# A change to a kernel

A Trainium2 kernel in Tile. Each change is traced through the code before it is run; then its result is given, and at the end why.

## The inputs

From the reference program:

~~~python
D_MODEL = 1024
BATCH = 1
SEQ = 512
DEPTH = 2
N_MIXERS = 2
N_HGRN_LAYERS = (DEPTH + 1) // 2
N_ATTN_LAYERS = DEPTH // 2
HGRN_EXPAND = 128
HGRN_HEADS = D_MODEL // HGRN_EXPAND
HGRN_HEAD_K = HGRN_EXPAND
HGRN_HEAD_V = D_MODEL // HGRN_HEADS
HGRN_CHUNK = 32
ATTN_HEAD_DIM = 64
ATTN_HEADS = D_MODEL // (2 * ATTN_HEAD_DIM)
ATTN_BLOCK = 128
ROPE_THETA = 10000.0
MOE_GROUPS = 4
MOE_EXPERTS_PER_GROUP = 8
MOE_EXPERTS = MOE_GROUPS * MOE_EXPERTS_PER_GROUP
MOE_TOP_K = 2
MOE_FF = D_MODEL // 2
MOE_BLOCK = 256
DEEPNORM_ALPHA = (2 * DEPTH) ** 0.25
DEEPNORM_BETA = (8 * DEPTH) ** -0.25
NORM_EPS = 1e-5
kernel_name = "hybrid_hgrn2_diffattn_hmoe_deepnorm"
_drawn_inputs = setup_inputs
def setup_inputs(seed: int = 0) -> dict:
    key = jax.random.key(seed)
    ks = jax.random.split(key, 24)
    D, F, E = D_MODEL, MOE_FF, MOE_EXPERTS
    nrm = lambda k, shape, s: jax.random.normal(k, shape, jnp.float32) * s
    hgrn_w_in = nrm(ks[6], (N_HGRN_LAYERS, D, 4 * D), D ** -0.5)
    hgrn_w_in = hgrn_w_in.at[:, :, 2 * D:3 * D].multiply(DEEPNORM_BETA)
    attn_w_in = nrm(ks[10], (N_ATTN_LAYERS, D, 3 * D), D ** -0.5)
    attn_w_in = attn_w_in.at[:, :, 2 * D:].multiply(DEEPNORM_BETA)
    return {
        "x": nrm(ks[0], (BATCH, SEQ, D), 1.0),
        "c": nrm(ks[1], (BATCH, D), 1.0),
        "ada_w": nrm(ks[2], (DEPTH, D, 6 * D), 0.5 * D ** -0.5),
        "ada_b": nrm(ks[3], (DEPTH, 6 * D), 0.02),
        "ln_g": 1.0 + nrm(ks[4], (DEPTH, 2, D), 0.02),
        "ln_b": nrm(ks[5], (DEPTH, 2, D), 0.02),
        "hgrn_w_in": hgrn_w_in,
        "hgrn_w_out": nrm(ks[7], (N_HGRN_LAYERS, D, D), DEEPNORM_BETA * D ** -0.5),
        "hgrn_lb": nrm(ks[8], (N_HGRN_LAYERS, HGRN_HEADS * HGRN_HEAD_K), 0.5),
        "hgrn_norm_w": 1.0 + nrm(ks[9], (N_HGRN_LAYERS, HGRN_HEAD_V), 0.02),
        "attn_w_in": attn_w_in,
        "attn_w_out": nrm(ks[11], (N_ATTN_LAYERS, D, D), DEEPNORM_BETA * D ** -0.5),
        "attn_lambda": nrm(ks[12], (N_ATTN_LAYERS, 4, ATTN_HEAD_DIM), 0.1),
        "attn_subln_w": 1.0 + nrm(ks[13], (N_ATTN_LAYERS, 2 * ATTN_HEAD_DIM), 0.02),
        "router_g_w": nrm(ks[14], (DEPTH, D, MOE_GROUPS), D ** -0.5),
        "router_g_b": nrm(ks[15], (DEPTH, MOE_GROUPS), 0.01),
        "router_e_w": nrm(ks[16], (DEPTH, D, E), D ** -0.5),
        "router_e_b": nrm(ks[17], (DEPTH, E), 0.01),
        "moe_w1": nrm(ks[18], (DEPTH, E, D, F), D ** -0.5),
        "moe_w3": nrm(ks[19], (DEPTH, E, D, F), D ** -0.5),
        "moe_w2": nrm(ks[20], (DEPTH, E, F, D), DEEPNORM_BETA * F ** -0.5),
    }
def setup_inputs(seed=0):
    import zlib
    import numpy as np
    out = dict(_drawn_inputs(seed))
    spreads = {}
    factors = {'ada_b': 4.767,
     'hgrn_norm_w': 146.846,
     'attn_lambda': 8.0,
     'attn_subln_w': 110.116,
     'router_g_b': 198.155,
     'router_e_b': 168.593}
    for name, (base, spread) in spreads.items():
        noise = np.random.default_rng([zlib.crc32(name.encode()), seed]).standard_normal(out[name].shape)
        drawn = base * np.exp(spread * noise) if base else spread * noise
        out[name] = __import__('jax').numpy.asarray(drawn.astype(out[name].dtype))
    for name, factor in factors.items():
        out[name] = (out[name] * factor).astype(out[name].dtype)
    return out
~~~

## The kernel

This version passes the check below. Parts that the changes do not touch are left out, as marked.

~~~python
import functools
import math
from contextlib import ExitStack
import concourse.bass as bass
import concourse.tile as tile
from concourse import mybir
from concourse._compat import with_exitstack
F32 = mybir.dt.float32
F32R = mybir.dt.float32r
BF16 = mybir.dt.bfloat16
I32 = mybir.dt.int32
U8 = mybir.dt.uint8
AF = mybir.ActivationFunctionType
OP = mybir.AluOpType
AX = mybir.AxisListType
PSUM = bass.MemoryType.PSUM
DRAM = bass.MemoryType.DRAM
D = 1024
S = 512
P = 128
NT = S // P
ND = D // P
FF = 512
NF = FF // P
NE = 32
NG = 4
NI = 39
NIP = 40
BIG = 3.0e38
MAGIC = 12582912.0
ALPHA = 4.0 ** 0.25
EPS = 1e-5
BLOB = (2 * ND * FF + NF * D)
NH = 8
LAMBDA_INIT = 0.8 - 0.6 * math.exp(-0.3)
class Ctx:
    pass
def make_consts(K):
    nc, pool = K.nc, K.consts
    K.ones_f = pool.tile([P, P], F32, name="ones_f")
    nc.vector.memset(K.ones_f, 1.0)
    K.jp = pool.tile([P, P], I32, name="jp")
    nc.gpsimd.iota(K.jp, pattern=[[1, P]], base=0, channel_multiplier=-1)
    K.ident = pool.tile([P, P], F32, name="ident")
    nc.vector.tensor_scalar(K.ident, K.jp, 0.0, None, op0=OP.is_equal)
    K.before = pool.tile([P, P], BF16, name="before")
    nc.vector.tensor_scalar(K.before, K.jp, 0.0, None, op0=OP.is_gt)
    K.ones_b = pool.tile([P, P], BF16, name="ones_b")
    nc.vector.memset(K.ones_b, 1.0)
    K.iota_f = pool.tile([P, P], F32, name="iota_f")
    nc.gpsimd.iota(K.iota_f, pattern=[[1, P]], base=0, channel_multiplier=0,
                   allow_small_or_imprecise_dtypes=True)
    K.iota_p = pool.tile([P, 1], F32, name="iota_p")
    nc.gpsimd.iota(K.iota_p, pattern=[[0, 1]], base=0, channel_multiplier=1,
                   allow_small_or_imprecise_dtypes=True)
    K.desc = pool.tile([P, NE], F32, name="desc")
    nc.gpsimd.iota(K.desc, pattern=[[-1, NE]], base=NE, channel_multiplier=0,
                   allow_small_or_imprecise_dtypes=True)
    K.tokm = pool.tile([P, 2, NT], F32, name="tokm")
    nc.gpsimd.iota(K.tokm, pattern=[[0, 2], [P, NT]], base=-1024, channel_multiplier=1,
                   allow_small_or_imprecise_dtypes=True)
    K.asgm = pool.tile([P, 2, NT], F32, name="asgm")
    nc.gpsimd.iota(K.asgm, pattern=[[1, 2], [2 * P, NT]], base=-4096, channel_multiplier=2,
                   allow_small_or_imprecise_dtypes=True)
def rsqrt(K, pool, out, v, n, table=False):
    nc = K.nc
    t = pool.tile([P, n], F32, name="rs_t", bufs=2)
# ... lines 68 to 74 left out
    for _ in range(1 if table else 3):
# ... lines 76 to 82 left out
def load_table(K, func):
    K.nc.scalar.activation(K.dummy[:, 1:2], K.dummy[:, 0:1], func)
def weave(main, *others):
    due = [0.0] * len(others)
    for _ in main:
        for i, (g, rate) in enumerate(others):
            due[i] += rate
            while due[i] >= 1.0:
                due[i] -= 1.0
                if next(g, "end") == "end":
                    due[i] = -1e9
def drain(*gens):
    for g in gens:
        for _ in g:
            pass
def alternate(*gens):
    live = list(gens)
    while live:
        for g in list(live):
            if next(g, "end") == "end":
                live.remove(g)
            else:
                yield
def chain(*gens):
    for g in gens:
        yield from g
class Stream:
    def __init__(self, K, blocks, hi=None, lo=None):
        self.K, self.todo, self.ready = K, [(b, j) for b in blocks for j in range(4)], []
        self.hi, self.lo = hi, lo
    def ahead(self, n):
        while len(self.ready) < n and self.todo:
            K, nc = self.K, self.K.nc
            blk, j = self.todo.pop(0)
            raw = K.stage.tile([P, 1024], F32, name="raw", bufs=12)
            nc.sync.dma_start(raw, blk[:, j * 1024:(j + 1) * 1024])
            if self.hi is None:
                hi = K.wp.tile([P, 2, 512], F32R, name="w_hi", bufs=4)
                lo = K.wp.tile([P, 2, 512], F32R, name="w_lo", bufs=4)
            else:
                hi, lo = self.hi[:, 2 * j:2 * j + 2, :], self.lo[:, 2 * j:2 * j + 2, :]
            raw2 = raw.rearrange("p (k n) -> p k n", k=2)
            nc.scalar.activation(hi, raw2, AF.Copy)
            K.lo_eng.tensor_tensor(lo, raw2, hi.bitcast(F32), OP.subtract)
            self.ready.append((hi, lo))
    def take(self):
        self.ahead(3)
        return self.ready.pop(0)
def wout(K, l):
    hi, lo = (K.wp.tile([P, ND, 512], F32R, name=n) for n in ("hh", "hl"))
    K.wout = [Stream(K, [K.w_out[l][0]], hi, lo), Stream(K, [K.w_out[l][1]])]
    for w in K.wout:
        for n in range(1, 5):
            K.lo_eng = K.nc.vector if n % 2 else K.nc.gpsimd
            w.ahead(n)
            yield
    K.lo_eng = K.nc.vector
def proj(K, st, psum, hh, hl, rows, done):
    nc = K.nc
    ps = [psum.tile([P, 512], F32, name=f"pj{i}") for i in range(4)]
    for j in range(4):
        hi, lo = st.take()
        for kk in range(2):
            k = 2 * j + kk
            for i in range(4):
                c = slice(i * P, (i + 1) * P)
                for n, (h, w) in enumerate(((hh, hi), (hl, hi), (hh, lo))):
                    b, e = (k == 0 and n == 0), (k == ND - 1 and n == 2)
                    if rows:
                        nc.tensor.matmul(ps[i], h[:, k, c], w[:, kk, :], start=b, stop=e)
                    else:
                        nc.tensor.matmul(ps[i], w[:, kk, c], h[:, k, :], start=b, stop=e)
                if i == 1 and K.later and k % 2:
                    K.later.pop(0)()
                if i % 2:
                    yield
    for i in range(4):
        done(i, ps[i])
    yield
def proj_rows(K, st, psum, hh, hl, done):
    nc = K.nc
    st.ahead(4)
    W = [st.ready.pop(0) for _ in range(4)]
    yield
    for t in range(NT):
        ps = psum.tile([P, 512], F32, name=f"pj{t}")
        c = slice(t * P, (t + 1) * P)
        for k in range(ND):
            hi, lo = W[k // 2]
            for n, (h, w) in enumerate(((hh, hi), (hl, hi), (hh, lo))):
                nc.tensor.matmul(ps, h[:, k, c], w[:, k % 2, :], start=(k == 0 and n == 0),
                                 stop=(k == ND - 1 and n == 2))
        yield
        done(t, ps)
def ada_half(K, l, s, pool):
    nc = K.nc
    acc = K.ap.tile([P, 512], F32, name="ada_acc", bufs=2)
    for j in range(4):
        w = K.stage.tile([P, 1024], F32, name="raw", bufs=12)
        nc.sync.dma_start(w, K.ada_w[l, s, :, j * 1024:(j + 1) * 1024])
        for i in range(2):
            k = 2 * j + i
            wk, c = w[:, i * 512:(i + 1) * 512], K.cond[:, k:k + 1]
            if pool:
                nc.scalar.activation(wk if k else acc, wk, AF.Copy, scale=c)
                if k:
                    nc.gpsimd.tensor_tensor(acc, acc, wk, OP.add)
            elif k:
                nc.vector.scalar_tensor_tensor(acc, wk, c, acc, op0=OP.mult, op1=OP.add)
            else:
                nc.vector.tensor_scalar(acc, wk, c, None, op0=OP.mult)
        if j < 3:
            yield
    return acc
def ada_cols_end(K, psum, tag, acc, l, v, h, out, plus):
    nc = K.nc
    s = 2 * v + h
    ps = psum.tile([P, 512], F32, name=tag)
    for c in range(4):
        nc.tensor.matmul(ps[:, c:c + 1], acc[:, c * P:(c + 1) * P], K.ones_f[:, 0:1], start=True, stop=True)
    nc.vector.scalar_tensor_tensor(out[:, 4 * h:4 * h + 4], ps[:, 0:4], plus,
                                   K.ada_bT[l][:, 4 * s:4 * s + 4], op0=OP.add, op1=OP.add)
def ada_cols_pe(K, psum, tag, l, v, h, out, plus):
    nc = K.nc
    s = 2 * v + h
    ps = psum.tile([P, 512], F32, name=tag)
    for j in range(4):
        w = K.stage.tile([P, 1024], F32, name="raw", bufs=12)
        nc.sync.dma_start(w, K.ada_w[l, s, :, j * 1024:(j + 1) * 1024])
        for i in range(2):
            k = 2 * j + i
            nc.tensor.matmul(ps[0:1, :], K.cond[:, k:k + 1], w[:, i * 512:(i + 1) * 512],
                             start=(k == 0), stop=(k == ND - 1))
        yield
    r = K.ap.tile([1, 512], F32, name="ada_b", bufs=2)
    nc.scalar.activation(r, ps[0:1, :], AF.Copy)
    ps = psum.tile([P, 512], F32, name=tag)
    for c in range(4):
        nc.tensor.matmul(ps[:, c:c + 1], r[:, c * P:(c + 1) * P], K.ones_f[0:1, 0:1], start=True, stop=True)
    nc.vector.scalar_tensor_tensor(out[:, 4 * h:4 * h + 4], ps[:, 0:4], plus,
                                   K.ada_bT[l][:, 4 * s:4 * s + 4], op0=OP.add, op1=OP.add)
    yield
def ada_row_end(K, psum, tag, acc, l, v, h, plus):
    nc = K.nc
    s = 2 * v + h
    b = K.ap.tile([1, 512], F32, name="ada_b", bufs=2)
    nc.sync.dma_start(b, K.ada_b[l:l + 1, s * 512:(s + 1) * 512])
    ps = psum.tile([P, 512], F32, name=tag)
    nc.tensor.matmul(ps[0:1, :], K.ones_f[:, 0:1], acc, start=True, stop=True)
    nc.vector.scalar_tensor_tensor(b, ps[0:1, :], plus, b, op0=OP.add, op1=OP.add)
    nc.gpsimd.dma_start(K.mod[l][v:v + 1, h * 512:(h + 1) * 512], b)
def ada(K, psum, tag, parts):
    last = None
    for i, (l, v, h, plus, out) in enumerate(parts):
        acc = yield from ada_half(K, l, 2 * v + h, i % 2)
        yield
        if last:
            last()
            yield
        if out is None:
            last = functools.partial(ada_row_end, K, psum, tag, acc, l, v, h, plus)
        else:
            last = functools.partial(ada_cols_end, K, psum, tag, acc, l, v, h, out, plus)
    last()
    yield
def hgrn(K, pool, psum, st, hh, hl, o):
    nc = K.nc
    lbv = pool.tile([P, 8 * 4], F32, name="lbv")
    nc.sync.dma_start(lbv[:, 0:8], K.hgrn_lb)
    e, r, lb, oml = (lbv[:, 8 * i:8 * i + 8] for i in range(4))
    z = pool.tile([P, 8], F32, name="lbz")
    nw = pool.tile([P, P], F32, name="nw")
    nc.sync.dma_start(nw, K.hgrn_norm.to_broadcast([P, P]))
    masks = pool.tile([P, 8, P], U8, name="masks")
    Ad = [pool.tile([P, 4, P], F32, name=f"Ad{i}") for i in range(2)]
    for a in Ad:
        nc.gpsimd.memset(a, 0.0)
    ss = pool.tile([P, NH, NT], F32, name="ss")
    rs = pool.tile([P, NH, NT], F32, name="rs")
    v = [pool.tile([P, NT, 512], F32, name=f"v{i}") for i in range(2)]
    qfk = {}
    def consts():
        nc.vector.tensor_tensor(z, e, e, OP.subtract)
        nc.scalar.activation(z, z, AF.Exp)
        nc.vector.reciprocal(r, z)
        nc.vector.tensor_tensor(z, z, r, OP.mult)
        nc.vector.tensor_tensor(lb, z, z, OP.subtract)
        nc.vector.tensor_scalar(oml, lb, -1.0, 1.0, op0=OP.mult, op1=OP.add)
        tmp = pool.tile([P, 512], F32, name="ada_acc", bufs=2).bitcast(I32)
        it, ip, xs, gt = (tmp[:, i * P:(i + 1) * P] for i in range(4))
        nc.gpsimd.iota(it, pattern=[[1, P]], base=0, channel_multiplier=0)
        nc.gpsimd.iota(ip, pattern=[[0, P]], base=0, channel_multiplier=1)
        nc.vector.tensor_tensor(xs, it, ip, OP.bitwise_xor)
        nc.vector.tensor_tensor(gt, it, ip, OP.is_gt)
        nc.vector.tensor_tensor(xs, xs, gt, OP.mult)
        for i in range(7):
            m = 1 << i
            nc.vector.tensor_scalar(gt, xs, float(2 * m), None, op0=OP.is_lt)
            nc.vector.scalar_tensor_tensor(masks[:, i, :], xs, float(m), gt, op0=OP.is_ge, op1=OP.mult)
        nc.vector.tensor_tensor(masks[:, 7, :], it, ip, OP.is_equal)
    def q_done(half):
        def f(i, ps):
            t = pool.tile([P, S], F32, name="q", bufs=6)
            nc.scalar.activation(t, ps, AF.Copy)
            qfk[4 * half + i] = [t]
        return f
    def z_done(half):
        def g(i, ps):
            h = 4 * half + i
            f = pool.tile([P, S], F32, name="f", bufs=4)
            k = pool.tile([P, S], F32, name="k", bufs=4)
            nc.scalar.activation(f, ps, AF.Sigmoid)
            nc.scalar.activation(k, ps, AF.Sigmoid, scale=-1.0)
            nc.vector.scalar_tensor_tensor(f, k, lb[:, h:h + 1], f, op0=OP.mult, op1=OP.add)
            nc.gpsimd.tensor_scalar(k, k, oml[:, h:h + 1], None, op0=OP.mult)
            qfk[h] += [f, k]
        return g
    def v_done(half):
        def g(t, ps):
            nc.scalar.activation(v[half][:, t, :], ps, AF.Copy)
        return g
    def scan(h):
        q, f, k = qfk[h]
        A = Ad[h % 2]
        def scores():
            return psum.tile([P, 4, P], F32, name="sc", bufs=2)
        sc = scores()
        for b in range(4):
            c = slice(b * P, (b + 1) * P)
            nc.tensor.matmul(sc[:, b, :], k[:, c], q[:, c], start=True, stop=True)
        nc.vector.tensor_tensor(q, q, f, OP.mult)
        nc.vector.copy_predicated(A, masks[:, 7, None, :].to_broadcast([P, 4, P]), sc)
        yield
        F = f
        Ao = pool.tile([P, 6, P], F32, name="Ao", bufs=2)
        for i in range(9):
# ... lines 319 to 321 left out
            if i < 7:
                n = P // (2 * m)
                qv = q.rearrange("p (b n w m) -> p b n w m", b=4, n=n, w=2)
                for b in range(4):
                    nc.tensor.matmul(sc[:, b, 0:64], k[:, b * P:(b + 1) * P], qv[:, b, :, 1, :],
                                     start=True, stop=True)
            elif i == 7:
                for b in range(2):
                    nc.tensor.matmul(sc[:, b, :], k[:, 2 * b * P:(2 * b + 1) * P],
                                     q[:, (2 * b + 1) * P:(2 * b + 2) * P], start=True, stop=True)
            else:
                for s in range(2):
                    nc.tensor.matmul(sc[:, 2 * s:2 * s + 2, :], k[:, s * P:(s + 1) * P], q[:, 2 * P:4 * P],
                                     start=True, stop=True)
            if i < 8:
                Fv = F.rearrange("p (b w) -> p b w", w=2)
                qw = q.rearrange("p (b w m) -> p b w m", b=nb, w=2)
                kw = k.rearrange("p (b w m) -> p b w m", b=nb, w=2)
                nc.vector.tensor_tensor(qw[:, :, 1, :], qw[:, :, 1, :],
                                        Fv[:, :, 0:1].to_broadcast([P, nb, m]), OP.mult)
                nc.vector.tensor_tensor(kw[:, :, 0, :], kw[:, :, 0, :],
                                        Fv[:, :, 1:2].to_broadcast([P, nb, m]), OP.mult)
                if i < 7:
                    F2 = pool.tile([P, nb], F32, name=f"F{i}", bufs=2)
                    nc.vector.tensor_tensor(F2, Fv[:, :, 0], Fv[:, :, 1], OP.mult)
                    F = F2
            if i < 7:
                mk = masks[:, i, :].rearrange("p (n w m) -> p n w m", n=n, w=2)[:, None, :, 1, :]
                ov = A.rearrange("p b (n w m) -> p b n w m", n=n, w=2)[:, :, :, 1, :]
                nc.vector.copy_predicated(ov, mk.to_broadcast([P, 4, n, m]),
                                          sc[:, :, 0:64].rearrange("p b (n m) -> p b n m", n=n))
            elif i == 7:
                nc.scalar.activation(Ao[:, 0:2, :], sc[:, 0:2, :], AF.Copy)
            else:
                nc.scalar.activation(Ao[:, 2:6, :], sc, AF.Copy)
            yield
        off = {(0, 1): 0, (2, 3): 1, (0, 2): 2, (0, 3): 3, (1, 2): 4, (1, 3): 5}
        po = psum.tile([P, NT, P], F32, name="po")
        vh, vc = v[h // 4], slice((h % 4) * P, (h % 4 + 1) * P)
        for t in range(NT):
            for s in range(t + 1):
                a = A[:, t, :] if s == t else Ao[:, off[s, t], :]
                nc.tensor.matmul(po[:, t, :], a, vh[:, s, vc], start=(s == 0), stop=(s == t))
        nc.vector.tensor_copy(o[:, :, h * P:(h + 1) * P], po)
        sq = pool.tile([P, P], F32, name="sq")
        for t in range(NT):
            nc.scalar.activation(sq, po[:, t, :], AF.Square, accum_out=ss[:, h, t:t + 1])
        yield
    def scans(half):
        for p in range(2):
            h = 4 * half + 2 * p
            yield from alternate(scan(h), scan(h + 1))
    gs = {}
    def g_done(half):
        def f(t, ps):
            g = v[0][:, t, :].rearrange("p (h v) -> p h v", h=4)
            pv = ps.rearrange("p (h v) -> p h v", h=4)
            nc.scalar.activation(g, pv, AF.Sigmoid)
            nc.vector.tensor_tensor(g, g, pv, OP.mult)
            nc.gpsimd.tensor_tensor(g, g, nw[:, None, :].to_broadcast([P, 4, P]), OP.mult)
            gs[half, t] = g
        return f
    def finish(h0, n, table=False):
        hs = slice(h0, h0 + n)
        sv, rv = (x[:, hs, :].rearrange("p h t -> p (h t)") for x in (ss, rs))
        nc.vector.tensor_scalar(sv, sv, 1.0 / P, EPS, op0=OP.mult, op1=OP.add)
        rsqrt(K, pool, rv, sv, n * NT, table)
        yield
        for t in range(NT):
            for h in range(h0, h0 + n):
                c = slice(h * P, (h + 1) * P)
                nc.vector.scalar_tensor_tensor(o[:, t, c], o[:, t, c], rs[:, h, t:t + 1],
                                               gs[h // 4, t][:, h % 4, :], op0=OP.mult, op1=OP.mult)
            yield
    def block(rows, done):
        return proj(K, st, psum, hh, hl, rows, done)
    mod = ada(K, psum, "ada", [(0, i, h, float(i == 4), None) for i in (2, 4, 3, 5) for h in range(2)]
              + [(1, i, h, float(i), K.h1s[1] if i else K.h1b[1]) for i in (0, 1) for h in range(2)])
    b0 = block(False, q_done(0))
    yield b0
    consts()
    attn_consts(K)
    weave(chain(b0, block(False, z_done(0)), block(True, v_done(0))), (mod, 0.75))
    s0 = scans(0)
    weave(chain(block(True, v_done(1)), block(False, q_done(1)), block(False, z_done(1))), (s0, 0.93), (mod, 0.4))
    drain(s0)
    s1 = scans(1)
    weave(block(True, g_done(0)), (s1, 1.25), (mod, 0.5))
    f0 = finish(0, 4)
    weave(block(True, g_done(1)), (s1, 1.25), (f0, 0.4), (mod, 0.5))
    drain(f0, mod)
    f1, w = finish(4, 2), wout(K, 0)
    weave(s1, (w, 0.6), (f1, 0.5))
    load_table(K, AF.Sqrt)
    drain(w, f1, finish(6, 2, True))
def attn_consts(K):
    nc, pool = K.nc, K.consts
    lp, pr = (K.ap.tile([P, 512], F32, name="ada_acc", bufs=2)[:, 0:256].rearrange("p (a b) -> p a b", a=4)
              for _ in range(2))
    nc.sync.dma_start(lp.rearrange("p a b -> p (a b)"), K.attn_lambda.to_broadcast([P, 256]))
    nc.vector.tensor_tensor(pr[:, 0:2, :], lp[:, 0:4:2, :], lp[:, 1:4:2, :], OP.mult)
    ls = pool.tile([P, 2], F32, name="ls")
    nc.vector.tensor_reduce(ls, pr[:, 0:2, :], AX.X, OP.add)
    nc.scalar.activation(ls, ls, AF.Exp)
    nlam = pool.tile([P, 1], F32, name="nlam")
    nc.vector.tensor_scalar(nlam, ls[:, 0:1], LAMBDA_INIT, None, op0=OP.add)
    nc.vector.tensor_tensor(nlam, ls[:, 1:2], nlam, OP.subtract)
    wn = pool.tile([P, P], F32, name="wn")
    nc.sync.dma_start(wn, K.attn_subln.to_broadcast([P, P]))
    nc.vector.tensor_scalar(wn, wn, 1.0 - LAMBDA_INIT, None, op0=OP.mult)
    cos = pool.tile([P, NT, 32], F32, name="cos")
    sin = pool.tile([P, NT, 32], F32, name="sin")
    nc.sync.dma_start(cos, K.rope[0])
    nc.sync.dma_start(sin, K.rope[1])
    ident_b = pool.tile([P, P], BF16, name="ident_b")
    nc.vector.tensor_copy(ident_b, K.ident)
    causal = pool.tile([P, P], BF16, name="causal")
    nc.vector.tensor_scalar(causal, K.jp, 0.0, -1e30, op0=OP.is_gt, op1=OP.mult)
    K.attn = nlam, wn, cos, sin, ident_b, causal
def attention(K, pool, psum, st, hh, hl, o):
    nc = K.nc
    nlam, wn, cos, sin, ident_b, causal = K.attn
    ss = pool.tile([P, NH, NT], F32, name="ss")
    rs = pool.tile([P, NH, NT], F32, name="rs")
    v = [pool.tile([P, NT, 512], F32, name=f"v{i}") for i in range(2)]
    T = {}
    def qk_done(name, half):
        def f(t, ps):
            if t == 0:
                T[name, half] = pool.tile([P, 4, S], F32, name=name, bufs=2)
            dst = T[name, half]
            pv = ps.rearrange("p (m w d) -> p m w d", m=8, w=2)
            tt = K.stage.tile([P, 1024], F32, name="raw", bufs=12)
            ta, tb = (tt[:, 512 * j:512 * j + 512].rearrange("p (m w d) -> p m w d", m=8, w=2) for j in range(2))
            for w in range(2):
                nc.vector.tensor_tensor(ta[:, :, w, :], pv[:, :, w, :],
                                        cos[:, t, None, :].to_broadcast([P, 8, 32]), OP.mult)
                nc.vector.tensor_tensor(tb[:, :, w, :], pv[:, :, 1 - w, :],
                                        sin[:, t, None, :].to_broadcast([P, 8, 32]), OP.mult)
                nc.gpsimd.tensor_tensor(ta[:, :, w, :], ta[:, :, w, :], tb[:, :, w, :],
                                        OP.add if w else OP.subtract)
            tf = tt[:, 0:512]
            def turn():
                tr = psum.tile([P, 4, P], F32, name="tr")
                for h in range(4):
                    nc.tensor.transpose(tr[:, h, :], tf[:, h * P:(h + 1) * P], K.ident)
                nc.scalar.activation(dst[:, :, t * P:(t + 1) * P], tr, AF.Copy)
            K.later.append(turn)
        return f
    def v_done(half):
        def f(t, ps):
            nc.scalar.activation(v[half][:, t, :], ps, AF.Copy)
        return f
    def heads(half, tags):
        qT, kT = T["qT", half], T["kT", half]
        units = [(4 * half + h, t) for h in range(4) for t in range(NT)]
        U = {}
        def score(u):
            h, t = units[u]
            n = (t + 1) * P
            sc = []
            for m in range(2):
                r = slice(64 * m, 64 * m + 64)
                x = psum.tile([P, S], F32, name=tags[(2 * u + m) % len(tags)])
                nc.tensor.matmul(x[:, 0:n], qT[r, h % 4, t * P:n], kT[r, h % 4, 0:n], start=True, stop=False)
                nc.tensor.matmul(x[:, t * P:n], ident_b, causal, start=False, stop=True)
                sc.append(x)
            U[u] = (h, t, n, sc)
        def probs(u):
            h, t, n, sc = U[u]
            z = pool.tile([P, 10], F32, name="st", bufs=4)
            mx, nm, l, c, cc = (z[:, 2 * j:2 * j + 2] for j in range(5))
            p = K.stage.tile([P, 1024], F32, name="raw", bufs=12).rearrange("p (m n) -> p m n", m=2)
            for m in range(2):
                nc.vector.tensor_reduce(mx[:, m:m + 1], sc[m][:, 0:n], AX.X, OP.max)
            nc.vector.tensor_scalar(nm, mx, -0.125, None, op0=OP.mult)
            for m in range(2):
                nc.scalar.activation(p[:, m, 0:n], sc[m][:, 0:n], AF.Exp, bias=nm[:, m:m + 1], scale=0.125,
                                     accum_out=l[:, m:m + 1])
            U[u] = (h, t, n, p, l, c, cc)
        def mix(u):
            h, t, n, p, l, c, cc = U[u]
            nc.vector.reciprocal(c, l)
            nc.vector.scalar_tensor_tensor(cc[:, 0:1], c[:, 1:2], nlam, l[:, 0:1], op0=OP.mult, op1=OP.mult)
            nc.vector.scalar_tensor_tensor(p[:, 0, 0:n], p[:, 1, 0:n], cc[:, 0:1], p[:, 0, 0:n],
                                           op0=OP.mult, op1=OP.add)
            tr = psum.tile([P, 4, P], F32, name="tr")
            for s in range(t + 1):
                nc.tensor.transpose(tr[:, s, :], p[:, 0, s * P:(s + 1) * P], K.ident)
            aT = pool.tile([P, 4, P], F32, name="aT", bufs=2)
            nc.scalar.activation(aT[:, 0:t + 1, :], tr[:, 0:t + 1, :], AF.Copy)
            U[u] = (h, t, c, aT)
        def av(u):
            h, t, c, aT = U.pop(u)
            po = psum.tile([P, S], F32, name="po")
            for s in range(t + 1):
                nc.tensor.matmul(po[:, 0:P], aT[:, s, :], v[half][:, s, (h % 4) * P:(h % 4 + 1) * P],
                                 start=(s == 0), stop=(s == t))
            nc.scalar.activation(o[:, t, h * P:(h + 1) * P], po[:, 0:P], AF.Copy, scale=c[:, 0:1])
            sq = pool.tile([P, P], F32, name="sq")
            nc.scalar.activation(sq, po[:, 0:P], AF.Square, scale=c[:, 0:1], accum_out=ss[:, h, t:t + 1])
        for u in range(len(units) + 2):
# ... lines 524 to 529 left out
            if 0 <= u - 2:
                av(u - 2)
            yield
    def finish(h0, n, table=False):
        hs = slice(h0, h0 + n)
        sv, rv = (x[:, hs, :].rearrange("p h t -> p (h t)") for x in (ss, rs))
        nc.vector.tensor_scalar(sv, sv, 1.0 / P, EPS, op0=OP.mult, op1=OP.add)
        rsqrt(K, pool, rv, sv, n * NT, table)
        yield
        for t in range(NT):
            for h in range(h0, h0 + n):
                c = slice(h * P, (h + 1) * P)
                nc.vector.scalar_tensor_tensor(o[:, t, c], o[:, t, c], rs[:, h, t:t + 1], wn,
                                               op0=OP.mult, op1=OP.mult)
            yield
    def block(done):
        return proj(K, st, psum, hh, hl, True, done)
    mod = ada(K, psum, "po", [(1, i, h, float(i == 4), None) for i in (2, 4, 3, 5) for h in range(2)])
    K.scratch = Ctx()
    K.scratch.lng, K.scratch.lnb = (v[1].rearrange("p t n -> p (t n)")[:, j * D:(j + 1) * D] for j in range(2))
    yield proj_rows(K, st, psum, hh, hl, qk_done("qT", 0))
    weave(chain(block(qk_done("kT", 0)), block(v_done(0))), (mod, 0.6), (K.rows, 0.3))
    drain(K.rows)
    s0 = heads(0, ["sc0", "sc1"])
    weave(chain(block(qk_done("qT", 1)), block(qk_done("kT", 1)), block(v_done(1))), (s0, 0.4), (mod, 0.6))
    drain(s0)
    drain(mod)
    s1 = heads(1, ["sc0", "sc1", "pj0", "pj1", "pj2", "pj3"])
    f0, f1, w = finish(0, 4), finish(4, 2), wout(K, 1)
    weave((next(s1) for _ in range(11)), (w, 0.5), (f0, 0.5))
    weave(s1, (w, 0.5), (f0, 0.5), (f1, 0.7))
    load_table(K, AF.Sqrt)
    drain(w, f0, f1, finish(6, 2, True))
def row_bcast(K, pool, name, src, t=None):
    t = pool.tile([P, D], F32, name=name) if t is None else t
    K.nc.sync.dma_start(t, src.to_broadcast([P, D]))
    return t
def norm_stats(K, pool, r):
    nc = K.nc
    bs = pool.tile([P, 2, 6], F32, name="bs", bufs=2)
    for h in range(2):
        nc.vector.bn_stats(bs[:, h, :], r[:, h * 512:(h + 1) * 512])
    mv = pool.tile([P, 4], F32, name="mv", bufs=2)
    nc.vector.bn_aggr(mv[:, 0:2], bs.rearrange("p a b -> p (a b)"))
    nc.vector.tensor_scalar(mv[:, 1:2], mv[:, 1:2], EPS, None, op0=OP.add)
    rsqrt(K, pool, mv[:, 2:3], mv[:, 1:2], 1, True)
    return mv
def mix_out(K, l, o, xsrc, ln_g, ln_b, wr, br, lg, h2d, xd):
    nc, tc = K.nc, K.tc
    with tc.tile_pool(name=f"mo{l}", bufs=1) as pool, tc.tile_pool(name=f"mop{l}", bufs=1, space=PSUM) as psum:
        g1, A1, B1 = (row_bcast(K, pool, n, K.mod[l][i:i + 1, :]) for n, i in (("g1", 2), ("A1", 4), ("B1", 3)))
        lng = row_bcast(K, pool, "lng", ln_g[l, 0:1, :])
        lnb = row_bcast(K, pool, "lnb", ln_b[l, 0:1, :])
        h2 = K.stage.tile([P, D], F32, name="raw", bufs=12)
# ... lines 584 to 586 left out
        lg_ps = psum.tile([P, NT, 64], F32, name="lg_ps")
        O, H = {}, {}
        def transposes(t):
            oh = pool.tile([P, ND, P], F32R, name="oh", bufs=2)
            ol = pool.tile([P, ND, P], F32R, name="ol", bufs=2)
            for half in range(2):
                tp = psum.tile([P, 4, P], F32, name="otp", bufs=2)
                for j in range(4):
                    k = half * 4 + j
                    nc.tensor.transpose(tp[:, j, :], o[:, t, k * P:(k + 1) * P], K.ident)
                c = slice(half * 4, half * 4 + 4)
                nc.scalar.activation(oh[:, c, :], tp, AF.Copy)
                nc.vector.tensor_tensor(ol[:, c, :], tp, oh[:, c, :].bitcast(F32), OP.subtract)
            O[t] = (oh, ol)
        def product(t):
            oh, ol = O.pop(t)
            xt, r = (K.stage.tile([P, D], F32, name="raw", bufs=12) for _ in range(2))
            nc.sync.dma_start(xt, xsrc[t * P:(t + 1) * P, :])
            for h in range(2):
                y = psum.tile([P, 512], F32, name=f"oy{h}")
                W = K.wout[h].ready
                for k in range(ND):
                    hi, lo = W[k // 2]
                    for n, (x, w) in enumerate(((oh, hi), (ol, hi), (oh, lo))):
                        nc.tensor.matmul(y, x[:, k, :], w[:, k % 2, :], start=(k == 0 and n == 0),
                                         stop=(k == ND - 1 and n == 2))
                c = slice(h * 512, (h + 1) * 512)
                nc.vector.tensor_tensor(r[:, c], y, g1[:, c], OP.mult)
                nc.vector.scalar_tensor_tensor(r[:, c], xt[:, c], ALPHA, r[:, c], op0=OP.mult, op1=OP.add)
            return r, xt
        def norm(t, r, xt):
            mv = norm_stats(K, pool, r)
            h2 = K.stage.tile([P, D], F32, name="raw", bufs=12)
# ... lines 620 to 630 left out
        def logits(t):
            h2 = H.pop(t)
            hT = pool.tile([P, ND, P], F32, name="hT")
            for half in range(2):
                tp = psum.tile([P, 4, P], F32, name="otp", bufs=2)
# ... lines 636 to 642 left out
            lt = psum.tile([36, P], F32, name="lt")
            for k in range(ND):
                nc.tensor.matmul(lt, wr[:, k, :], hT[:, k, :], start=(k == 0), stop=(k == ND - 1))
            ls = pool.tile([36, P], F32, name="lsb", bufs=2)
# ... lines 647 to 659 left out
class MoeOut:
    def __init__(self, K, pool, y2d, xd, g2):
        self.K, self.pool = K, pool
# ... lines 663 to 665 left out
        for t in range(NT):
            yv = y2d[t * 2 * P:(t + 1) * 2 * P, :].rearrange("(p k) d -> p k d", k=2)
            y = [K.stage.tile([P, D], F32, name="raw", bufs=12) for _ in range(2)]
# ... lines 669 to 676 left out
    def load(self, t, xd):
        self.x[t] = self.K.stage.tile([P, D], F32, name="raw", bufs=12)
        self.K.nc.sync.dma_start(self.x[t], xd[t * P:(t + 1) * P, :])
    def rows(self, t):
        y = self.y[t]
        self.K.nc.vector.scalar_tensor_tensor(y, self.x[t], ALPHA, y, op0=OP.mult, op1=OP.add)
        return y, norm_stats(self.K, self.pool, y)
def moe_route(K, T, l, lg, mp, yp, rp, early, fill):
    nc = K.nc
    def tile_(shape, name, dt=F32, tag=None):
        return mp.tile(shape, dt, name=name, tag=tag or f"r_{name}")
    G = lg[:, :, 0:NG]
    S1 = [P, NT]
    rt_ps = rp.tile([P, 512], F32, name="rt_ps")
# ... lines 691 to 694 left out
    def onehot(src, n, m, eq, cand, cm, out):
        nc.vector.tensor_reduce(m, src, AX.X, OP.max)
        nc.vector.tensor_tensor(eq, src, m[:, :, None].to_broadcast([P, NT, n]), OP.is_equal)
        nc.vector.tensor_tensor(cand, eq, K.desc[:, None, NE - n:].to_broadcast([P, NT, n]), OP.mult)
        nc.vector.tensor_reduce(cm, cand, AX.X, OP.max)
        nc.vector.tensor_tensor(out, cand, cm[:, :, None].to_broadcast([P, NT, n]), OP.is_equal)
# ... lines 701 to 708 left out
    M = tile_([P, 2, NT, NE], "M")
# ... lines 710 to 715 left out
    for t in range(NT):
        nc.tensor.matmul(cnt_ps, K.ones_b, M12[:, t, :], start=(t == 0), stop=(t == NT - 1))
    nc.tensor.matmul(rc_ps, K.before, M12, start=True, stop=False)
    for t in range(1, NT):
        nc.tensor.matmul(rc_ps[:, t:, :], K.ones_b, M12[:, 0:NT - t, :], start=False, stop=(t == NT - 1))
    nbv, ibase = tile_([P, NE], "nbv"), tile_([P, NE], "ibase")
    cs = [tile_([P, 16 + NE], f"cs{i}") for i in range(2)]
# ... lines 723 to 748 left out
    nc.vector.tensor_reduce(tt[:, 2:3], sc[3], AX.X, OP.add)
    nc.tensor.matmul(tt_ps, tt, K.ident[:, 0:NIP + 8], start=True, stop=True)
    nc.vector.tensor_copy(T.tab, tt_ps)
    nc.vector.tensor_copy(T.n, iend[0:1, NE - 1:NE])
# ... lines 753 to 769 left out
    NA = 2 * NT
    slot, item = tile_([P, NA], "slot"), tile_([P, NA], "item")
# ... lines 772 to 777 left out
    A = tile_([P, NA, NIP], "A")
# ... lines 779 to 781 left out
    B = yp.tile([P, D], F32, name="B", tag="yo0").rearrange("p (a n) -> p a n", a=NA)
# ... lines 783 to 785 left out
    AFD = yp.tile([P, D], F32, name="AFD", tag="yo1")[:, 0:NA * 3 * NIP]
    AFD = AFD.rearrange("p (a f i) -> p a f i", a=NA, f=3)
    def field(i, f):
        nc.vector.tensor_tensor(AFD[:, :, i, :], A,
                                f.rearrange("p k t -> p (k t)")[:, :, None].to_broadcast([P, NA, NIP]), OP.mult)
# ... lines 791 to 801 left out
def moe(K, l, lg, h2d, y2d, blob):
    nc, tc = K.nc, K.tc
    NC1, NCH = 8, 12
    T = Ctx()
    with tc.tile_pool(name=f"my{l}", bufs=1) as yp, tc.tile_pool(name=f"mx{l}", bufs=1) as mp, \
            tc.tile_pool(name=f"mxp{l}", bufs=1, space=PSUM) as pp:
        T.tab = mp.tile([4, NIP + 8], I32, name="tab")
        T.first = mp.tile([1, 1], I32, name="first")
        T.n = mp.tile([1, 1], I32, name="nitems")
        T.idx_t = mp.tile([P, NIP], I32, name="idx_t")
        T.idx_a = mp.tile([P, NIP], I32, name="idx_a")
        T.w = mp.tile([P, NIP], F32, name="w_it")
        raw = [K.stage.tile([P, 1024], F32, name="raw", bufs=12) for j in range(NCH)]
        wh = [mp.tile([P, 1024], F32R, name=f"wh{j}") for j in range(NCH)]
        wl = [mp.tile([P, 1024], F32R, name=f"wl{j}") for j in range(NCH)]
        xg = [mp.tile([P, D], F32, name=f"xg{j}") for j in range(2)]
        for x in xg:
            nc.gpsimd.memset(x, 0.0)
        cur = mp.tile([P, 1], I32, name="cur")
        xh = [mp.tile([P, ND, P], F32R, name=f"xh{j}") for j in range(2)]
        xl = [mp.tile([P, ND, P], F32R, name=f"xl{j}") for j in range(2)]
        s = mp.tile([P, FF], F32, name="s")
        g = mp.tile([P, FF], F32, name="g")
        gh = mp.tile([P, NF, P], F32R, name="gh")
        gl = mp.tile([P, NF, P], F32R, name="gl")
        tp = [pp.tile([P, 4, P], F32, name=f"tp{j}") for j in range(2)]
        a1 = pp.tile([P, FF], F32, name="a1")
        a3 = pp.tile([P, FF], F32, name="a3")
        pg = pp.tile([P, NF, P], F32, name="pg")
        y = [pp.tile([P, 512], F32, name=f"y{h}") for h in range(2)]
        def load(r, i, hi):
            return nc.sync.value_load(T.tab[r:r + 1, i:i + 1], min_val=0, max_val=hi)
        def fetch(e, more, chunks):
            for j in chunks:
                src = blob[bass.ds(e, 1), :, j * 1024:(j + 1) * 1024].rearrange("o p n -> (o p) n")
                if more is None:
                    nc.sync.dma_start(raw[j], src)
                else:
                    nc.sync.dma_start(raw[j], src, cond=(more == 1))
        def split(chunks, lo=None):
            for j in chunks:
                nc.scalar.activation(wh[j], raw[j], AF.Copy)
                (lo or nc.vector).tensor_tensor(wl[j], raw[j], wh[j].bitcast(F32), OP.subtract)
        def gather(i):
            nc.gpsimd.indirect_dma_start(
                out=xg[i % 2], out_offset=None, in_=h2d,
                in_offset=bass.IndirectOffsetOnAxis(ap=T.idx_t[:, i:i + 1], axis=0),
                bounds_check=S - 1, oob_is_err=False)
        def prep(i):
            for half in range(2):
                for j in range(4):
                    k = half * 4 + j
                    nc.tensor.transpose(tp[half][:, j, :], xg[i % 2][:, k * P:(k + 1) * P], K.ident)
                c = slice(half * 4, half * 4 + 4)
                h = xh[i % 2][:, c, :]
                nc.scalar.activation(h, tp[half], AF.Copy)
                nc.vector.tensor_tensor(xl[i % 2][:, c, :], tp[half], h.bitcast(F32), OP.subtract)
        def hidden(i):
            th, tl = xh[i % 2], xl[i % 2]
            for k in range(ND):
                for n, (x, w) in enumerate(((th, wh), (th, wl), (tl, wh))):
                    st, sp = (k == 0 and n == 0), (k == ND - 1 and n == 2)
                    nc.tensor.matmul(a1, x[:, k, :], w[k][:, 0:FF], start=st, stop=sp)
                    nc.tensor.matmul(a3, x[:, k, :], w[k][:, FF:2 * FF], start=st, stop=sp)
        def gate(i):
            nc.scalar.activation(s, a1, AF.Silu)
            nc.vector.scalar_tensor_tensor(g, s, T.w[:, i:i + 1], a3, op0=OP.mult, op1=OP.mult)
        def gate_t():
            for c in range(NF):
                nc.tensor.transpose(pg[:, c, :], g[:, c * P:(c + 1) * P], K.ident)
            nc.scalar.activation(gh, pg, AF.Copy)
            nc.vector.tensor_tensor(gl, pg, gh.bitcast(F32), OP.subtract)
        def down():
            for c in range(NF):
                j = NC1 + c
                for n, (x, w) in enumerate(((gh, wh), (gh, wl), (gl, wh))):
                    st, sp = (c == 0 and n == 0), (c == NF - 1 and n == 2)
                    for h in range(2):
                        nc.tensor.matmul(y[h], x[:, c, :], w[j][:, h * 512:(h + 1) * 512], start=st, stop=sp)
        def put(i, idx):
            o = yo[i % 2]
            nc.scalar.activation(o[:, 0:512], y[0], AF.Copy)
            nc.vector.tensor_copy(o[:, 512:1024], y[1])
            nc.gpsimd.indirect_dma_start(
                out=y2d, out_offset=bass.IndirectOffsetOnAxis(ap=idx, axis=0),
                in_=o, in_offset=None, bounds_check=2 * S - 1, oob_is_err=False)
        first, second = range(0, NC1), range(NC1, NCH)
        def early():
            fetch(load(0, 0, NE - 1), None, range(0, 5))
        moe_route(K, T, l, lg, mp, yp, pp, early, lambda: split(range(0, 3)))
        yo = [yp.tile([P, D], F32, name=f"yo{j}") for j in range(2)]
# ... lines 893 to 939 left out
def kernel_body(ctx, tc, x, cT, ada_w, ada_b, ada_bT, ln_g, ln_b, ln_gT, ln_bT, hgrn_w_in, hgrn_w_out,
# ... lines 941 to 944 left out
    K = Ctx()
    K.nc, K.tc = nc, tc
    K.ada_w, K.ada_b = ada_w, ada_b
    K.hgrn_lb, K.hgrn_norm = hgrn_lb, hgrn_norm
    K.attn_lambda, K.attn_subln, K.rope = attn_lambda, attn_subln, rope
    K.w_out = [hgrn_w_out, attn_w_out]
    K.later = []
    K.lo_eng = nc.vector
    K.consts = ctx.enter_context(tc.tile_pool(name="consts", bufs=1))
    K.stage = ctx.enter_context(tc.tile_pool(name="stage", bufs=1))
    dram = ctx.enter_context(tc.tile_pool(name="dram", bufs=1, space=DRAM))
    c = K.consts.tile([P, ND], F32, name="c")
    nc.sync.dma_start(c, cT)
    K.ada_bT = [K.consts.tile([P, 48], F32, name=f"ada_bT{l}") for l in range(2)]
    for l in range(2):
        nc.sync.dma_start(K.ada_bT[l], ada_bT[l])
    K.dummy = K.consts.tile([P, 2], F32, name="dummy")
    nc.vector.memset(K.dummy, 0.0)
    make_consts(K)
    K.cond = K.consts.tile([P, ND], F32, name="cond")
    nc.scalar.activation(K.cond, c, AF.Sigmoid)
    nc.vector.tensor_tensor(K.cond, K.cond, c, OP.mult)
    wr = [K.consts.tile([P, ND, 36], F32, name="wr") for l in range(2)]
    br = [K.consts.tile([P, 36], F32, name="br") for l in range(2)]
    K.h1s = [K.consts.tile([P, ND], F32, name=f"h1s{l}") for l in range(2)]
    K.h1b = [K.consts.tile([P, ND], F32, name=f"h1b{l}") for l in range(2)]
    g2 = [K.consts.tile([P, D], F32, name="g2") for l in range(2)]
    gT = K.consts.tile([P, 2, ND], F32, name="gT")
    nc.sync.dma_start(gT[:, 0, :], ln_gT)
    nc.sync.dma_start(gT[:, 1, :], ln_bT)
    lg = [K.consts.tile([P, NT, 36], F32, name="lg") for l in range(2)]
    K.mod = [dram.tile([6, D], F32, name=f"mod{l}") for l in range(2)]
    xd = [dram.tile([S, D], F32, name=f"xd{l}") for l in range(2)]
    x1d = dram.tile([S, D], F32, name="x1d")
    h2d = [dram.tile([S, D], F32, name=f"h2d{l}") for l in range(2)]
    y2d = [dram.tile([2 * S, D], F32, name=f"y2d{l}") for l in range(2)]
    def fill0(psum, st, hh, hl, o, b0):
        a, b = K.h1s[0], K.h1b[0]
        def turn(k):
            tp = psum.tile([P, S], F32, name="sc", bufs=2)
            for t in range(NT):
                nc.tensor.transpose(tp[:, t * P:(t + 1) * P], o[:, t, k * P:(k + 1) * P], K.ident)
            h = K.ap.tile([P, S], F32, name="ada_acc", bufs=2)
            nc.scalar.activation(h, tp, AF.Identity, bias=b[:, k:k + 1], scale=a[:, k:k + 1])
            nc.scalar.activation(hh[:, k, :], h, AF.Copy)
            nc.vector.tensor_tensor(hl[:, k, :], h, hh[:, k, :].bitcast(F32), OP.subtract)
        for half in range(2):
# ... lines 992 to 996 left out
            for k in range(4 * half, 4 * half + 4):
                turn(k)
                if half == 0 and k:
                    next(b0), next(b0)
            yield
    def fill1(psum, st, hh, hl, o, b0):
        with tc.tile_pool(name="xin1", bufs=1) as xp:
# ... lines 1004 to 1010 left out
            R = {}
            def rows(t):
                R[t], mv = out.rows(t)
                nc.vector.scalar_tensor_tensor(mv[:, 3:4], mv[:, 0:1], -1.0, mv[:, 2:3], op0=OP.mult, op1=OP.mult)
                R[t] = R[t], mv
            def norm(t):
                r, mv = R.pop(t)
                nc.scalar.activation(o[:, t, :], r, AF.Identity, bias=mv[:, 3:4], scale=mv[:, 2:3])
            def turn(t):
                c = slice(t * P, (t + 1) * P)
                for half in range(2):
                    tp = psum.tile([P, 4, P], F32, name=f"sc{half}")
                    h = K.ap.tile([P, 4, P], F32, name="aT", bufs=2)
# ... lines 1024 to 1034 left out
            norm(0)
            next(b0)
            for t in range(NT):
                if t + 1 < NT:
                    rows(t + 1)
                turn(t)
                next(b0)
                if t + 1 < NT:
                    norm(t + 1)
            drain(b0)
        lng = row_bcast(K, None, None, ln_g[0, 1:2, :], K.scratch.lng)
        lnb = row_bcast(K, None, None, ln_b[0, 1:2, :], K.scratch.lnb)
        def rows():
            for t in range(NT):
                x1 = K.stage.tile([P, D], F32, name="raw", bufs=12)
                nc.gpsimd.tensor_tensor(x1, o[:, t, :], lng, OP.mult)
                yield
                nc.gpsimd.tensor_tensor(x1, x1, lnb, OP.add)
                nc.gpsimd.dma_start(x1d[t * P:(t + 1) * P, :], x1)
                yield
        K.rows = rows()
    blocks = [[hgrn_w_in[i] for i in (0, 2, 4, 5, 1, 3, 6, 7)], [attn_w_in[i] for i in (0, 2, 4, 1, 3, 5)]]
    def layer(l):
        with tc.tile_pool(name=f"lp{l}", bufs=1) as lp, tc.tile_pool(name=f"wp{l}", bufs=1) as wp:
            K.wp = wp
            o = lp.tile([P, NT, D], F32, name="o")
            st = Stream(K, blocks[l])
            hh = wp.tile([P, ND, S], F32R, name="hh")
            hl = wp.tile([P, ND, S], F32R, name="hl")
            with tc.tile_pool(name=f"mix{l}", bufs=1) as pool, \
                    tc.tile_pool(name=f"mixp{l}", bufs=1, space=PSUM) as psum:
                K.ap = pool
                g = (attention if l else hgrn)(K, pool, psum, st, hh, hl, o)
                b0 = next(g)
                if l:
                    fill1(psum, st, hh, hl, o, b0)
                else:
                    drain(fill0(psum, st, hh, hl, o, b0))
                nc.sync.dma_start(wr[l], router_w[l])
                nc.sync.dma_start(br[l], router_b[l:l + 1, :].to_broadcast([P, 36]))
                drain(g)
                row_bcast(K, None, None, K.mod[l][5:6, :], g2[l])
            mix_out(K, l, o, x1d if l else x, ln_g, ln_b, wr[l], br[l], lg[l], h2d[l], xd[l])
        moe(K, l, lg[l], h2d[l], y2d[l], blob[l])
    layer(0)
    layer(1)
    with tc.tile_pool(name="fin", bufs=1) as fp:
# ... lines 1082 to 1093 left out
    def cols(w, n):
        return np.ascontiguousarray(
            w.reshape(ND, P, n, 512).transpose(2, 1, 0, 3).reshape(n, P, ND * 512))
# ... lines 1097 to 1129 left out
def kernel(**inputs):
    import numpy as _np
    import concourse.bacc as _bacc
    import concourse.tile as _tile
    from concourse import mybir as _mybir
    from concourse.bass_utils import run_bass_kernel_spmd as _run
    nc = _bacc.Bacc("TRN2", target_bir_lowering=False, num_devices=1)
    arrays, args = {}, []
    for name, a in _arrange(inputs).items():
        arrays[f"in_{name}_dram"] = a
        args.append(nc.dram_tensor(f"in_{name}_dram", a.shape, _mybir.dt.from_np(a.dtype), kind="ExternalInput").ap())
    dt = _mybir.dt.from_np(_np.dtype("float32"))
    args.append(nc.dram_tensor("out_0_dram", (S, D), dt, kind="ExternalOutput").ap())
# ... lines 1143 to 1147 left out
~~~

## The check

Each version is built for the chip and then run in the instruction-level simulator with its race detector on. The run must end, and the outputs must be finite and agree with the reference within bounds. A version can fail by a data race, a semaphore race, a deadlock, NaN or inf, wrong values, a read of memory that it has not written, or a refusal by the build. The simulator fills memory that was never written with NaN and refuses most reads of bytes that still belong to an earlier tile. Tile gives a tile its slot at its first write; tiles of one tag take their slots in the order in which the code first writes them, while other ready work may be reordered; a deadlock over slots is found when the kernel is built. The race detector takes semaphore waits and drains, with what follows from them, as order. Queue order serves between TensorE's matmuls and transposes, except in the row-tile case below; on another engine it does not order a compute instruction's write after an earlier compute instruction's read, whatever the distance. It also counts as data races, when nothing orders them, two engines on one PSUM bank and 32-partition quadrant, reads included; two matmuls from different row tiles of one tiling mode into one bank and quadrant; and two Pool instructions in which different Q7 cores both read or both write the same 16 partitions, the cores being counted from each operand's start partition. A wait on an engine's compute instruction covers its earlier compute instructions. Most reads of SBUF or PSUM bytes last written under another tensor's name are refused, padding included.

## Change 1, to the kernel above

~~~diff
--- before.py
+++ after.py
@@ -234,7 +234,7 @@
 def ada(K, psum, tag, parts):
     last = None
     for i, (l, v, h, plus, out) in enumerate(parts):
-        acc = yield from ada_half(K, l, 2 * v + h, i % 2)
+        acc = yield from ada_half(K, l, 2 * v + h, l == 0 and i % 2)
         yield
         if last:
             last()
@@ -398,10 +398,10 @@
     mod = ada(K, psum, "ada", [(0, i, h, float(i == 4), None) for i in (2, 4, 3, 5) for h in range(2)]
               + [(1, i, h, float(i), K.h1s[1] if i else K.h1b[1]) for i in (0, 1) for h in range(2)])
     b0 = block(False, q_done(0))
+    consts()
     yield b0
-    consts()
+    weave(chain(b0, block(False, z_done(0)), block(True, v_done(0))), (mod, 0.75))
     attn_consts(K)
-    weave(chain(b0, block(False, z_done(0)), block(True, v_done(0))), (mod, 0.75))
     s0 = scans(0)
     weave(chain(block(True, v_done(1)), block(False, q_done(1)), block(False, z_done(1))), (s0, 0.93), (mod, 0.4))
     drain(s0)
@@ -416,8 +416,8 @@
     drain(w, f1, finish(6, 2, True))
 def attn_consts(K):
     nc, pool = K.nc, K.consts
-    lp, pr = (K.ap.tile([P, 512], F32, name="ada_acc", bufs=2)[:, 0:256].rearrange("p (a b) -> p a b", a=4)
-              for _ in range(2))
+    t = K.stage.tile([P, 1024], F32, name="raw", bufs=12)
+    lp, pr = (t[:, i * 256:i * 256 + 256].rearrange("p (a b) -> p a b", a=4) for i in range(2))
     nc.sync.dma_start(lp.rearrange("p a b -> p (a b)"), K.attn_lambda.to_broadcast([P, 256]))
     nc.vector.tensor_tensor(pr[:, 0:2, :], lp[:, 0:4:2, :], lp[:, 1:4:2, :], OP.mult)
     ls = pool.tile([P, 2], F32, name="ls")
~~~

### Trace

1. The hunks in order.
- `ada`: the `pool` flag of `ada_half` becomes `l == 0 and i % 2`. For layer-1 parts with odd `i`, the work on `acc` (tag `ada_acc`, bufs=2) and `wk` (tag `raw`) changes engine.
- `hgrn`: `consts()` moves ahead of `yield b0`, so ahead of `fill0`. It touches `tmp` (tag `ada_acc`), `masks`, `lbv`, `z`.
- `hgrn`: `attn_consts(K)` moves behind the first `weave`. It touches the `K.consts` tiles and `lp`, `pr`.
- `attn_consts`: `lp`, `pr` become columns 0:256 and 256:512 of one `raw` tile (bufs=12).

2. First hunk, engines. In `hgrn`'s list, parts 0 to 7 have l=0 and keep `i % 2`. Parts 8 to 11 and all eight parts in `attention` get False. With False, k=0 runs `nc.vector.tensor_scalar(acc, wk, c, None, op0=OP.mult)`, which writes all of [128, 512]. Then k=1..7 run `scalar_tensor_tensor(acc, wk, c, acc, ...)`. The result is the sum over k of wk·c, which the ScalarE and GpSimd branch also forms. All operands are fp32 SBUF starting at partition 0, so both tensor inputs share a quadrant. `acc` is written in full before its first read.

3. First hunk, slots. Does the engine change close a cycle on `ada_acc`? Part i writes `acc`(i), then `last()` issues the matmul that reads `acc`(i−1), and only then does part i+1 begin. Part 2 needs the slot of part 0, whose reader was traced at the end of part 1. Part 11 needs the slot of part 9, read at the end of part 10. Every releasing reader precedes the write that waits for it, on any engine. The `raw` tile `w` is now only read, and its readers follow its DMA directly.

4. Second hunk. What does `consts()` read? `e` is `lbv[:, 0:8]`, loaded by `nc.sync.dma_start(lbv[:, 0:8], K.hgrn_lb)` at the top of `hgrn`, before the call. `r`, `lb`, `oml` and `z` are written before use inside `consts`. `it` and `ip` come from the two iotas, and `xs` and `gt` from VectorE. Nothing from `fill0` is needed. The two iotas only write, each from partition 0, so the same Q7 core serves the same partitions.

5. Does `tmp` block `fill0`? `tmp` now takes the first `ada_acc` slot, and `turn(0)`'s `h` is first written after it. A later tile of that tag may need `tmp` released. The last reader is `nc.vector.tensor_tensor(masks[:, 7, :], it, ip, OP.is_equal)`, which depends only on the iotas. Part of `fill0` is left out (lines 992 to 996), and what it allocates there is not assumed. All accesses to `tmp` are traced before any of `fill0`, so no release of `tmp` can hang on it.

6. Third hunk, readers. `K.attn` is unpacked in `attention`, in layer 1, long after the new call. `K.jp` and `K.ident` come from `make_consts`. `lb` is first used in `z_done(0)`, after `consts()`.

7. Where does `mod` stand at the new call? Each `proj` yields 4·2·2+1 = 17 times. `fill0` consumes 6 yields of `b0` (k=1,2,3, twice each), by the printed lines, so the weave runs 11+17+17 = 45 steps. At rate 0.75 that gives 33 steps of `mod`. Part 0 takes 4 yields and later parts 5, so part 5 ends at 29. Yields 30 to 33 belong to part 6, whose `last()` for part 5 is still pending. Both `ada_acc` slots are therefore live. `attn_consts` no longer uses that tag, because `lp` and `pr` now come from `raw`.

8. Is a `raw` slot free for `t`? In `ahead`, each `raw` tile is read by `nc.scalar.activation(hi, raw2, AF.Copy)` and the `lo` subtract immediately after its DMA. `take` runs `ahead(3)` and pops one, so two `w_hi`/`w_lo` pairs are queued of bufs=4 and their slots do not wait on later code. `ada_half` reads each `w` before it yields. No `raw` tile traced before `t` has a reader traced after it, so the twelve slots free without later work.

9. Written bytes of `t`. The DMA writes `lp`, columns 0:256 viewed [P, 4, 64] and flattened again, under `t`'s name. `nc.vector.tensor_tensor(pr[:, 0:2, :], lp[:, 0:4:2, :], lp[:, 1:4:2, :], OP.mult)` reads rows 0,2 and 1,3 of `lp` and writes columns 256:384. `tensor_reduce(ls, pr[:, 0:2, :], ...)` reads exactly 256:384. Columns 384:1024 are never read, and input and output do not overlap. These write-then-read pairs on one tile are ordered by the semaphores Tile generates.

10. Neighbours and space. The `Exp` on `ls` now falls between `v_done` copies and later Sigmoids. The Trainium skill, "ScalarE: Activation LUTs", states that the back end places a table load before each activation needing one. No tag grows, and `ada_acc` keeps its 2 KiB from `acc`.

11. Weighing. No step found a fault. The riskiest new access is the first write to `t` in mid-weave, with both `ada_acc` slots held. It is closed by `t = K.stage.tile([P, 1024], F32, name="raw", bufs=12)`, a tag whose earlier tiles all have their readers already traced. The unprinted part of `fill0` leaves a small doubt. The version should pass.

Verdict before the run: it passes the check (chance of passing: 90 in 100).

### Result

The version passed the check.

## Why change 1 passed

A near version deadlocked:

~~~text
DeadlockException: Deadlock detected!
Tile ada_acc_945 (needed by I-947, InstTensorTensor from kernel.py::422) is waiting for a slot of tag 'ada_acc' (without tag= or offset=, a tile's tag is its name) of pool 'mix0' (bufs=2); all of that tag's slots are held by ada_acc_893, ada_acc_944.
Tile raw_1383 (needed by I-1384, InstDMACopy from kernel.py::182) is waiting for a slot of tag 'raw' (without tag= or offset=, a tile's tag is its name) of pool 'stage' (bufs=12); all of that tag's slots are held by raw_1030, raw_1054, raw_1107, raw_1113, raw_1151, raw_1189, raw_1211, raw_1279, raw_1302, raw_1330, raw_1344, raw_969.
[cut]
~~~

From that version to this one:

~~~diff
--- before.py
+++ after.py
@@ -417,6 +417,6 @@
 def attn_consts(K):
     nc, pool = K.nc, K.consts
-    lp, pr = (K.ap.tile([P, 512], F32, name="ada_acc", bufs=2)[:, 0:256].rearrange("p (a b) -> p a b", a=4)
-              for _ in range(2))
+    t = K.stage.tile([P, 1024], F32, name="raw", bufs=12)
+    lp, pr = (t[:, i * 256:i * 256 + 256].rearrange("p (a b) -> p a b", a=4) for i in range(2))
     nc.sync.dma_start(lp.rearrange("p a b -> p (a b)"), K.attn_lambda.to_broadcast([P, 256]))
     nc.vector.tensor_tensor(pr[:, 0:2, :], lp[:, 0:4:2, :], lp[:, 1:4:2, :], OP.mult)
~~~

The tight place is the moved call `attn_consts(K)`, which now stands after the first `weave`, with `mod` stopped in the middle of its parts. `ada` holds an `acc` of tag `ada_acc` (bufs=2) until a deferred `last()`, which is traced after the call.

The deciding rule comes from the code and the message: a tile whose tag is full waits for a release, and the releasing reader must not depend on that tile.

In the near version `lp` and `pr` were two `ada_acc` tiles. `nc.vector.tensor_tensor(pr[:, 0:2, :], lp[:, 0:4:2, :], lp[:, 1:4:2, :], OP.mult)` needs both at once. The message shows `ada_acc_945`, needed by I-947, waiting on `ada_acc_893` and `ada_acc_944`. Line 422 of the near version is that multiply, so `ada_acc_945` is its output `pr`. `ada_acc_944`, made just before it, is `lp`, and `ada_acc_893` is an `acc` of `mod`. `lp` frees only after I-947. The reader that frees the latest `acc` is in the `last()` traced after the next part's `acc`, and the next `acc` is first written after `pr`. That `last()` does not read the next `acc`, and the message is cut, so the exact link that holds it back is not shown. The wait of `raw_1383` is likely a consequence. The build found the cycle, so no program existed.

In the original kernel the same lines ran before the first `weave`, when `mod` held no `acc`. Here `t = K.stage.tile([P, 1024], F32, name="raw", bufs=12)` puts both views in one tile, so the call takes one slot of another tag.

The trace in hindsight. Steps 7 and 8 decided it: `ada_acc` is held across the new call, and `t` comes from `raw`. 

Step 7's counts, 45 weave steps and 33 of `mod`, rested on the left-out part of `fill0`. So did "Both `ada_acc` slots are therefore live". The near message lists one `acc` and `lp` as holders at the deadlock. This does not refute the step: the pending `last()` for part 5 is traced ahead of the next `acc`, and as ready work it may be scheduled early and free its slot for `lp`. One pinned slot is enough for the cycle, so the step's conclusion stands. Steps 5 and 8 also leaned on those left-out lines. The pass settles step 11's doubt about `fill0` for the build and the simulator; a chip was not run.

To carry over. When a block that allocates from a shared tag is moved into the middle of an interleaved generator, count the tag's slots pinned by readers traced later, and compare the remainder with the greatest number of that tag's tiles the block needs live at once.
